# A change to a kernel

A Trainium2 kernel in raw Bass. Each change is traced through the code before it is run; then its result is given, and at the end why.

## The inputs

From the reference program:

~~~python
D_MODEL = 1024
BATCH = 1
SEQ = 2048
DEPTH = 1
CHUNK = 64
Q_BLOCK = 128
N_MIXERS = 3
D_FF = 4 * D_MODEL
EPS = 1e-6
A_HEADS = 8
A_HEAD_DIM = D_MODEL // (2 * A_HEADS)
A_V_DIM = 2 * A_HEAD_DIM
POOL_WINDOWS = (2, 4, 8, 16)
POOL_GROUP = D_MODEL // len(POOL_WINDOWS)
C_HEADS = 8
C_HEAD_DIM = D_MODEL // C_HEADS
C_KV_HEADS = 2
IDX_HEADS = 8
IDX_DIM = 64
TOPK_MAX = 256
C_SPLIT_SIZES = (C_HEADS * C_HEAD_DIM, C_KV_HEADS * C_HEAD_DIM, C_KV_HEADS * C_HEAD_DIM,
                 IDX_HEADS * IDX_DIM, IDX_DIM, IDX_HEADS)
C_IN = sum(C_SPLIT_SIZES)
kernel_name = "hybrid_diffattn_pool_dsa_trunk"
_drawn_inputs = setup_inputs
def setup_inputs(seed: int = 0) -> dict:
    key = jax.random.key(seed)
    ks = jax.random.split(key, 24)
    f32 = jnp.float32
    nA, nB, nC = _n_layers_of(0), _n_layers_of(1), _n_layers_of(2)
    def w(k, shape, fan_in, gain=1.0):
        return jax.random.normal(k, shape, f32) * (gain * fan_in ** -0.5)
    def g(k, shape):
        return 1.0 + 0.02 * jax.random.normal(k, shape, f32)
    def lam(k, shape):
        return 0.1 * jax.random.normal(k, shape, f32)
    return {
        "x": jax.random.normal(ks[0], (BATCH, SEQ, D_MODEL), f32),
        "norm1_g": g(ks[1], (DEPTH, D_MODEL)),
        "norm2_g": g(ks[2], (DEPTH, D_MODEL)),
        "a_w_in": w(ks[3], (nA, D_MODEL, 3 * D_MODEL), D_MODEL),
        "a_q_norm_g": g(ks[4], (nA, A_HEAD_DIM)),
        "a_k_norm_g": g(ks[5], (nA, A_HEAD_DIM)),
        "a_lambda_q1": lam(ks[6], (nA, A_HEAD_DIM)),
        "a_lambda_k1": lam(ks[7], (nA, A_HEAD_DIM)),
        "a_lambda_q2": lam(ks[8], (nA, A_HEAD_DIM)),
        "a_lambda_k2": lam(ks[9], (nA, A_HEAD_DIM)),
        "a_subln_g": g(ks[10], (nA, A_V_DIM)),
        "a_w_out": w(ks[11], (nA, A_HEADS * A_V_DIM, D_MODEL), A_HEADS * A_V_DIM, 0.5),
        "b_w_group": w(ks[12], (nB, len(POOL_WINDOWS), POOL_GROUP, POOL_GROUP), POOL_GROUP),
        "b_scale": g(ks[13], (nB, D_MODEL)),
        "c_w_in": w(ks[14], (nC, D_MODEL, C_IN), D_MODEL),
        "c_q_norm_g": g(ks[15], (nC, C_HEAD_DIM)),
        "c_k_norm_g": g(ks[16], (nC, C_HEAD_DIM)),
        "c_w_out": w(ks[17], (nC, C_HEADS * C_HEAD_DIM, D_MODEL), C_HEADS * C_HEAD_DIM, 0.5),
        "mlp_w1": w(ks[18], (DEPTH, D_MODEL, D_FF), D_MODEL),
        "mlp_w2": w(ks[19], (DEPTH, D_FF, D_MODEL), D_FF, 0.5),
    }
def setup_inputs(seed=0):
    import zlib
    import numpy as np
    out = dict(_drawn_inputs(seed))
    spreads = {}
    factors = {'norm1_g': 3.651,
     'norm2_g': 4.854,
     'a_q_norm_g': 7.743,
     'a_k_norm_g': 6.673,
     'a_lambda_q1': 5.427,
     'a_lambda_k2': 8.0,
     'a_subln_g': 6.43}
    for name, (base, spread) in spreads.items():
        noise = np.random.default_rng([zlib.crc32(name.encode()), seed]).standard_normal(out[name].shape)
        drawn = base * np.exp(spread * noise) if base else spread * noise
        out[name] = __import__('jax').numpy.asarray(drawn.astype(out[name].dtype))
    for name, factor in factors.items():
        out[name] = (out[name] * factor).astype(out[name].dtype)
    return out
~~~

## The kernel

This version passes the check below. Parts that the changes do not touch are left out, as marked.

~~~python
from contextlib import ExitStack
from dataclasses import dataclass
import concourse.bass as bass
from concourse import mybir
F32 = mybir.dt.float32
F32R = mybir.dt.float32r
BF16 = mybir.dt.bfloat16
ACT = mybir.ActivationFunctionType
ALU = mybir.AluOpType
AX = mybir.AxisListType
P = 128
S, D, DFF = 2048, 1024, 4096
H, DH = 8, 64
HD = 2 * DH
NT = S // P
KT = D // P
HALF = KT // 2
BANK = 512
TPB = BANK // P
EPS = 1e-6
SCALE = DH ** -0.5
LAMBDA_INIT = 0.2
MASKED = -1e30
# ... lines 24 to 29 stand in the diff
    return min(BANK, (t + 1) * P - bank * BANK)
def pieces_of(t, m):
    nb = banks_of(t)
    if nb == 1:
        return [(0, 1, 2 * m + t % 2)]
    if nb == 2:
        return [(0, 2, 2 * m)]
    if nb == 3:
        wide, narrow = (2, 0) if t % 2 else (0, 2)
        return [(2, 1, narrow + 1), (0, 2, wide)] if m else [(0, 2, wide), (2, 1, narrow)]
    return [(0, 2, 0), (2, 2, 2)]
def piece_keys(t, first, banks):
    return slice(first * BANK, min((first + banks) * BANK, (t + 1) * P))
def count_of(t):
# ... lines 44 to 78 stand in the diff
    return users
LAST_USERS = last_users()
def output_tile(h, j):
    return j - OUT0 if h == H - 1 else -2
def turn_order():
    order = [("qk", n) for n in range(NT - 1)]
# ... lines 85 to 100 stand in the diff
        order += [("o", t + 1, n) for n in range(2)] if t + 1 < NT else []
    return order
TURNS = {what: i for i, what in enumerate(turn_order())}
# ... lines 104 to 111 left out
    return range(2) if t % 2 == 0 else range(2, NP)
def stage_places():
# ... lines 114 to 126 stand in the diff
            group = (11, 12, 13, 14, 15)
        for o in made_with(t):
            place = group[order.get(group, 0) % len(group)]
            order[group] = order.get(group, 0) + 1
# ... lines 131 to 134 left out
Y_STAGE = {11: (4, 0), 12: (6, 0), 13: (4, 1), 14: (6, 1), 15: (2, 1)}
# ... lines 136 to 138 left out
def attention_engines(nc, ctx, x, norm1_g, w_in, q_g, k_g, lambdas, w_out, sub_g, norm2_g, o_dram, u_dram,
                      h_dram, u_ops, at, banks, mlp):
    def sb(name, shape, dt=F32):
        return ctx.enter_context(nc.sbuf_tensor(name, shape, dt))
    def sem(name):
        return ctx.enter_context(nc.semaphore(name))
# ... lines 145 to 162 left out
    xh = at("xh", [P, 2, D], F32, 172)
# ... lines 164 to 208 left out
    def stage(pair, o):
        place = STAGE[pair, o][0]
        if place < 8:
            cols = slice(place // 2 * BANK, (place // 2 + 1) * BANK)
# ... lines 213 to 215 left out
        first, half = Y_STAGE[place]
# ... lines 217 to 242 left out
    v_hi_set, v_lo_set, qk_normed, qk_turned = (
        sem("v_hi_set"), sem("v_lo_set"), sem("qk_normed"), sem("qk_turned"))
    q_hi_set, k_hi_set, q_lo_set, k_lo_set = (
        sem("q_hi_set"), sem("k_hi_set"), sem("q_lo_set"), sem("k_lo_set"))
    scored, piece_max, bias_set, exp_done = (
        sem("scored"), sem("piece_max"), sem("bias_set"), sem("exp_done"))
    mask_set = sem("mask_set")
    z_summed, z_inverted, c_set = sem("z_summed"), sem("z_inverted"), sem("c_set")
    combined = sem("combined")
    p_turned, pt_hi_set, pt_lo_set, pv_done = (
        sem("p_turned"), sem("pt_hi_set"), sem("pt_lo_set"), sem("pv_done"))
# ... lines 254 to 262 left out
    xr_loaded = [sem("xr_loaded0"), sem("xr_loaded1")]
    multiplied, h_set, h_squared = sem("multiplied"), sem("h_set"), sem("h_squared")
    h_var_set, h_rs_set, u2_normed, u2_turned = (
        sem("h_var_set"), sem("h_rs_set"), sem("u2_normed"), sem("u2_turned"))
    u2_hi_set, u2_lo_set, u2_kept, u2_sum_set = (
# ... lines 268 to 273 stand in the diff
        for n in pieces:
            if hp:
# ... lines 276 to 294 left out
    def pe_project(pe, n, half, quarters=(0, 1)):
# ... lines 296 to 315 left out
    def act_keep_qkv(act, n):
        act.wait_ge(proj_half, 2 * n + 2)
        if n >= 2:
            act.wait_ge(qk_normed, n - 1)
            act.wait_ge(v_lo_set, n - 1)
# ... lines 321 to 347 left out
    def act_v(act, n):
        hp, j = split(n)
        act.wait_ge(qkv_kept, n + 1)
        if hp >= 2:
            act.wait_ge(pv_done, (hp - 1) * GROUPS)
        act.activation(v_s[hp % 2][:, j, 0:HD], qkv[:, n % 2, 2 * HD:3 * HD], ACT.Copy).then_inc(v_hi_set, 1)
    def low_v(engine, n):
# ... lines 355 to 357 left out
        engine.tensor_tensor(v[:, j, HD:2 * HD], qkv[:, n % 2, 2 * HD:3 * HD],
                             v[:, j, 0:HD].bitcast(F32), ALU.subtract).then_inc(v_lo_set, 1)
    def slot_of(*what):
        return TURNS[what] % 2
    def wait_slot(pe, *what):
# ... lines 363 to 365 left out
        last = TURN_LIST[at - 2]
        if last[0] == "p":
            pe.wait_ge(pt_lo_set, group_count(last[1], last[2]))
# ... lines 369 to 372 left out
        else:
            pe.wait_ge(k_lo_set, last[1] + 1)
    def wait_rows_used(pe, t, n):
        pair = t // 2
        if t % 2 == 0:
            pe.wait_ge(u2_lo_set, NP * pair + n + 1)
            pe.wait_ge(u2_kept, 3 * pair + n + 1)
        elif n == 0:
            pe.wait_ge(u2_kept, 3 * pair + 3)
        else:
            pe.wait_ge(u2_sum_set, 4 * pair + 3)
# ... lines 384 to 393 left out
    def act_turned_qk(act, n):
# ... lines 395 to 397 left out
        if hp:
            act.wait_ge(scored, scores_through(n - NT))
        act.activation(q_hi[:, :, rows], turned(slot, 0), ACT.Copy, scale=g_q[:, :]).then_inc(q_hi_set, 1)
        act.activation(k_s[hp % 2][:, :, rows], turned(slot, 1), ACT.Copy).then_inc(k_hi_set, 1)
    def dve_turned_qk(dve, n):
# ... lines 403 to 406 left out
        dve.scalar_tensor_tensor(q_lo[:, :, rows], turned(slot, 0), g_q[:, :],
                                 q_hi[:, :, rows].bitcast(F32), ALU.mult, ALU.subtract)\
           .then_inc(q_lo_set, 1)
# ... lines 410 to 421 stand in the diff
                pe.wait_ge(exp_done, max(piece_count(*user) for user in LAST_USERS[a, m, k]))
            for bank in range(first, first + banks):
                at, width = place + bank - first, bank_width(t, bank)
                keys = slice(bank * BANK, bank * BANK + width)
                masked = bank == banks_of(t) - 1 and not own_mask(t)
                if masked:
                    pe.matmul(scores[:, at, width - DH:width], mask_l[:, :], mask_r[:, :],
                              start=True, stop=False, skip_group_check=True)
                pe.matmul(scores[:, at, 0:width], q_hi[:, m, rows], k_s[h % 2][:, m, keys],
                          start=not masked, stop=False, skip_group_check=True)
                last = pe.matmul(scores[:, at, 0:width], q_lo[:, m, rows], k_s[h % 2][:, m, keys],
# ... lines 433 to 439 stand in the diff
        dve.wait_ge(scored, piece_count(a, m, k))
        if own_mask(t):
            dve.memset(scores[0:DH, place + banks - 1, bank_width(t, banks - 1) - DH:bank_width(t, banks - 1)],
                       MASKED).then_inc(mask_set, 1)
            dve.wait_ge(mask_set, masks_through(a, m))
        if np == 1:
            dve.tensor_reduce(bias[:, par, m:m + 1], piece, AX.X, ALU.max, negate=True).then_inc(bias_set, 1)
            return
        dve.tensor_reduce(mx[:, m, k:k + 1], piece, AX.X, ALU.max).then_inc(piece_max, 1)
        if k == np - 1:
            dve.wait_ge(piece_max, wide_count(a, m, k))
# ... lines 451 to 457 stand in the diff
                act.wait_ge(u_normed, NT)
                act.wait_ge(u_turned, NT)
            if m == 0 and a >= 2:
                act.wait_ge(p_turned, groups_through(a - 2))
# ... lines 462 to 468 stand in the diff
        dst = (p_all[:, par, :] if m == 0 else p1)[:, keys]
        act.activation(dst, flat[:, place * BANK:place * BANK + keys.stop - keys.start], ACT.Exp,
# ... lines 471 to 477 stand in the diff
            if a >= 2:
                dve.wait_ge(z_inverted, a - 1)
            zs = z[:, par, :]
            dve.tensor_reduce(zs, z_part[:, par, :, 0:np], AX.X, ALU.add).then_inc(z_summed, 1)
# ... lines 482 to 484 left out
        dve.reciprocal(rz[:, par, :], zs).then_inc(z_inverted, 1)
# ... lines 486 to 489 left out
        cols = slice(0, (t + 1) * P)
        dve.scalar_tensor_tensor(p_all[:, par, cols], p1[:, cols], neg_c[:, par:par + 1],
                                 p_all[:, par, cols], ALU.mult, ALU.add).then_inc(combined, 1)
    def pe_turn_p(pe, a, n):
# ... lines 494 to 523 stand in the diff
            pe.matmul(o_acc[:, 0:2 * HD], pt_hi[:, g % 2, c * P:(c + 1) * P], v, start=(n == 0 and c == 0),
                      stop=False, skip_group_check=True)
            last = pe.matmul(o_acc[:, 0:HD], pt_lo[:, g % 2, c * P:(c + 1) * P], v[:, 0:HD], start=False,
                             stop=(n == nb - 1 and c == tiles - 1), skip_group_check=True)
        last.then_inc(pv_done, 1)
    def act_output_low(act, a):
        par = a % 2
        act.wait_ge(pv_done, groups_through(a))
# ... lines 532 to 534 left out
    def dve_output(dve, a):
        par = a % 2
        dve.wait_ge(o_low_set, a + 1)
        if a >= 2:
            dve.wait_ge(o_stored[par], 16 * (a // 2))
        dve.scalar_tensor_tensor(o_sum[:, par, :], o_acc[:, 0:HD], rz[:, par, 0:1], o_tmp[:, par, :],
                                 ALU.mult, ALU.add).then_inc(o_summed, 1)
    def act_square_output(act, a):
        par = a % 2
        act.wait_ge(o_summed, a + 1)
        act.activation(o_tmp[:, par, :], o_sum[:, par, :], ACT.Square, scale=HD ** -0.5,
                       accum_out=o_ss[:, par:par + 1]).then_inc(o_squared, 1)
    def pool_output(pool, a):
        par = a % 2
# ... lines 549 to 554 left out
    def act_norm_output(act, a):
        par = a % 2
        act.wait_ge(o_rs_set, a + 1)
# ... lines 558 to 564 stand in the diff
    def load_u(sp, n):
# ... lines 566 to 570 left out
    def high_w_out(act, kt):
        if kt == 0:
            act.wait_ge(proj_half, 2 * ALL)
        act.wait_ge(w_out_loaded[kt // HALF], 16 * HALF)
        act.activation(w_out_hi[:, kt, :], w_out_raw[:, kt, :], ACT.Copy).then_inc(w_out_hi_set, 1)
    def low_w_out(engine, kt):
        engine.wait_ge(w_out_hi_set, kt + 1)
        engine.tensor_tensor(w_out_lo[:, kt, :], w_out_raw[:, kt, :], w_out_hi[:, kt, :].bitcast(F32),
                             ALU.subtract).then_inc(w_out_lo_set, 1)
    def o_row(t):
        return p_all[:, 0, 0:D] if t == NT - 1 else o_in
    def load_o(sp, t):
        if t == 0:
            for n in range(4):
                sp.wait_ge(w_lo_set[n], H)
            sp.wait_ge(proj_half, 2 * ALL)
            sp.dma_start(g2_row[:, :], norm2_g.to_broadcast([P, D])).then_inc(g2_loaded, 16)
        elif t < NT - 1:
            sp.wait_ge(o_turned, 2 * t)
        else:
            sp.wait_ge(p_turned, groups_through(ALL - 2))
# ... lines 592 to 604 stand in the diff
    def store_u2(sp, t):
        pair = t // 2
        for o in made_with(t):
            sp.wait_ge(u2_lo_set, NP * pair + o + 1)
            factor = u_ops[pair // 4, FACTORS.index(MADE[o])].rearrange("k p i c -> i p k c")
            sp.dma_start(factor[pair % 4], stage(pair, o).bitcast(F32)).then_inc(u2_stored[STAGE[pair, o][0]], 16)
    def pe_turn_o(pe, t):
        if t == NT - 1:
            pe.wait_ge(o_last_loaded, 16)
        else:
            pe.wait_ge(o_loaded, 16 * (t + 1))
        for n in range(2):
            wait_slot(pe, "o", t, n)
            for c in range(HALF):
                kt = n * HALF + c
                rows = o_row(t)[:, kt * P:(kt + 1) * P]
                if t >= NT - 2 and kt == KT - 1:
                    pe.wait_ge(o_normed, ALL - NT + t + 1)
                    rows = o_sum[:, t % 2, :]
                last = pe.transpose(turn[:, slot_of("o", t, n), c * P:(c + 1) * P], rows, ident[:, :])
            last.then_inc(o_turned, 1)
    def act_turned_o(act, t):
        for n in range(2):
            act.wait_ge(o_turned, 2 * t + n + 1)
            if t >= 2:
                act.wait_ge(multiplied, 2 * (t - 1))
            act.activation(ot_hi[:, t % 2, n * BANK:(n + 1) * BANK], turn[:, slot_of("o", t, n), :], ACT.Copy,
                           scale=g_o[:, :]).then_inc(ot_hi_set, 1)
    def dve_turned_o(dve, t):
        for n in range(2):
            dve.wait_ge(ot_hi_set, 2 * t + n + 1)
            cols = slice(n * BANK, (n + 1) * BANK)
            dve.scalar_tensor_tensor(ot_lo[:, t % 2, cols], turn[:, slot_of("o", t, n), :], g_o[:, :],
                                     ot_hi[:, t % 2, cols].bitcast(F32), ALU.mult, ALU.subtract)\
               .then_inc(ot_lo_set, 1)
    def product_bank(t, d):
        return proj if t <= NT - OUT0 else scores[:, 2 * (t % 2) + d, :]
    def pe_product(pe, t, d, parts=(0, 1)):
        if parts[0] == 0:
            if d == 0:
                pe.wait_ge(ot_lo_set, 2 * t + 2)
                pe.wait_ge(w_out_lo_set, KT)
            if t == 0 and d == 0:
                pe.wait_ge(qkv_kept, ALL)
            elif t <= NT - OUT0:
                pe.wait_ge(h_set, 2 * t + d)
            elif t <= NT - OUT0 + 2:
                pe.wait_ge(exp_done, scores_through(ALL - 1))
            else:
                pe.wait_ge(h_set, 2 * (t - 2) + d + 1)
        cols = slice(d * BANK, (d + 1) * BANK)
        for part in parts:
            for kt in range(part * HALF, part * HALF + HALF):
                for o, w in ((ot_hi, w_out_hi), (ot_hi, w_out_lo), (ot_lo, w_out_hi)):
                    last = pe.matmul(product_bank(t, d)[:, 0:BANK], o[:, t % 2, kt * P:(kt + 1) * P], w[:, kt, cols],
                                     start=(kt == 0 and o is ot_hi and w is w_out_hi),
                                     stop=(kt == KT - 1 and o is ot_lo))
        if parts[-1] == 1:
            last.then_inc(multiplied, 1)
    def dve_residual(dve, t, d):
        part = xh[:, t % 2, d * BANK:(d + 1) * BANK]
        dve.wait_ge(multiplied, 2 * t + d + 1)
        dve.wait_ge(xr_loaded[t % 2], 16 * (t // 2 + 1))
        dve.tensor_tensor(part, product_bank(t, d)[:, 0:BANK], part, ALU.add).then_inc(h_set, 1)
    def act_square_h(act, t):
        act.wait_ge(h_set, 2 * t + 2)
        if t:
            act.wait_ge(u2_turned, 2 * t)
        if t >= 2:
            act.wait_ge(h_var_set, t - 1)
        act.activation(u2_nat[:, :], xh[:, t % 2, :], ACT.Square, scale=D ** -0.5,
                       accum_out=h_ss[:, t % 2:t % 2 + 1]).then_inc(h_squared, 1)
    def pool_factor_h(pool, t):
        par = t % 2
        pool.wait_ge(h_squared, t + 1)
        pool.tensor_tensor(h_var[:, par:par + 1], h_ss[:, par:par + 1], eps[:, :], ALU.add).then_inc(h_var_set, 1)
# ... lines 681 to 685 left out
    def dve_norm_u2(dve, t):
        dve.wait_ge(h_rs_set, t + 1)
        if t == 0:
            dve.wait_ge(g2_loaded, 16)
        dve.scalar_tensor_tensor(u2_nat[:, :], xh[:, t % 2, :], h_rs[:, t % 2:t % 2 + 1], g2_row[:, :],
                                 ALU.mult, ALU.mult).then_inc(u2_normed, 1)
    def u2_bank(t, n):
        return scores[:, n, :] if t == NT - 1 else turn[:, slot_of("u", t, n), :]
    def pe_turn_u2(pe, t):
# ... lines 695 to 697 left out
        for n in range(2):
            if t < NT - 1:
                wait_slot(pe, "u", t, n)
            for c in range(HALF):
                kt = n * HALF + c
# ... lines 703 to 707 left out
    def act_factor(act, t, o):
        pair = t // 2
        place, uses = STAGE[pair, o]
        sums = {"s3": 1, "s2": 2, "s1": 3, "s4": 4}
# ... lines 712 to 714 left out
        if name in sums:
            act.wait_ge(u2_sum_set, 4 * pair + sums[name])
        else:
            act.wait_ge(u2_turned, 2 * t + (1 if name == "a11" else 2))
            if name == "a22":
                act.wait_ge(u2_sum_set, 4 * pair + sums["s2"])
# ... lines 721 to 730 stand in the diff
    def act_keep_u2(act, t, n):
        pair = t // 2
        if t == 0 and n == 0:
            act.wait_ge(qk_normed, ALL)
            act.wait_ge(v_lo_set, ALL)
            act.wait_ge(qk_var_set, ALL)
        elif n == 0:
            act.wait_ge(u2_lo_set, NP * pair)
# ... lines 739 to 754 left out
    def low_factor(dve, t, o):
        pair = t // 2
# ... lines 757 to 759 left out
        dve.wait_ge(u2_hi_set, NP * pair + o + 1)
        dve.tensor_tensor(staged(pair, o, 1), by_k(row), staged(pair, o, 0).bitcast(F32), ALU.subtract)\
           .then_inc(u2_lo_set, 1)
    def dve_turned_u2(dve, t):
        pair = t // 2
# ... lines 765 to 769 left out
        dve.wait_ge(u2_kept, 3 * pair + 2)
        dve.wait_ge(u2_lo_set, NP * pair + 2)
# ... lines 772 to 775 left out
        dve.wait_ge(u2_sum_set, 4 * pair + 1)
# ... lines 777 to 779 left out
        dve.wait_ge(u2_kept, 3 * pair + 3)
        dve.tensor_tensor(sum_row, u2_bank(t, 1), sum_row, ALU.add).then_inc(u2_sum_set, 1)
        dve.wait_ge(u2_sum_set, 4 * pair + 2)
# ... lines 783 to 799 left out
    def sync(sp):
# ... lines 801 to 822 left out
        for a in range(ALL):
# ... lines 824 to 828 left out
            if h == H - 1 and j < 2:
                if j == 0:
                    sp.wait_ge(scored, scores_through(a - 1))
                else:
                    sp.wait_ge(pv_done, groups_through(a - 2))
# ... lines 834 to 847 left out
        for t in range(NT - OUT0, NT):
# ... lines 849 to 855 left out
            if t == NT - 3:
                sp.wait_ge(pv_done, groups_through(ALL - 1))
                mlp.load_first_w1(sp)
            store_u2(sp, t - 1)
            if t == NT - 3:
                sp.wait_ge(scored, scores_through(ALL - 1))
# ... lines 862 to 871 left out
        for place in (1, 3, 5, 7):
# ... lines 873 to 875 left out
        for par in range(2):
            sp.wait_ge(o_stored[par], 16 * (ALL // 2 - 1))
    def gpsimd(pool):
# ... lines 879 to 898 left out
        for j in range(NT):
# ... lines 900 to 904 left out
            pool_norm_qk(pool, j)
# ... lines 906 to 928 stand in the diff
                low_weights(pool, h + 2, 1)
# ... lines 930 to 932 left out
                low_v(pool, n)
# ... lines 934 to 943 stand in the diff
            pool_factor_h(pool, t)
# ... lines 945 to 947 left out
    def scalar(act):
# ... lines 949 to 987 left out
        def first_step(a, n, nb):
# ... lines 989 to 998 left out
            if n < ALL:
                act_keep_qkv(act, n)
                act_square_qk(act, n)
# ... lines 1002 to 1010 stand in the diff
            act_exp(act, a, 0, 0)
# ... lines 1012 to 1026 left out
            if n - 1 < ALL:
                act_turned_qk(act, n - 1)
# ... lines 1029 to 1037 stand in the diff
                act_square_h(act, t)
# ... lines 1039 to 1052 stand in the diff
            if j == NT - 1 and h + 2 < H:
                act_split_weights(act, h + 2, (0, 1))
# ... lines 1055 to 1064 left out
                act_turned_p(act, a - 1, 3)
            if n < ALL:
# ... lines 1067 to 1073 stand in the diff
            if j == NT - 1 and h + 2 < H:
                act_split_weights(act, h + 2, (2, 3))
# ... lines 1076 to 1085 stand in the diff
        act_output_low(act, ALL - 2)
# ... lines 1087 to 1093 stand in the diff
        act_turned_o(act, t + 1)
        act_output_low(act, ALL - 1)
        act_square_output(act, ALL - 1)
        act_square_h(act, t)
# ... lines 1098 to 1106 left out
    def vector(dve):
# ... lines 1108 to 1158 left out
        dve.wait_ge(lam_step, 4)
        def first_step(a, n, nb):
            dve_combine(dve, a - 1)
            dve_max(dve, a, 0, 0)
            dve_max(dve, a, 1, 0)
            dve_turned_p(dve, a - 1, 0)
            dve_output(dve, a - 2)
            for g in range(1, nb):
                dve_turned_p(dve, a - 1, g)
            dve_combine(dve, a)
            dve_output(dve, a - 1)
            if n < ALL:
# ... lines 1171 to 1176 stand in the diff
            dve_max(dve, a, 1, 0)
            for g in range(nb):
# ... lines 1179 to 1196 left out
            if t >= 0:
                dve_norm_u2(dve, t)
        def big_step(a, n, nb):
            h, j = split(a)
# ... lines 1201 to 1207 stand in the diff
                dve_residual(dve, t, 0)
            if t >= 1:
# ... lines 1210 to 1216 left out
                dve_turned_p(dve, a - 1, 1)
            if t >= 0:
# ... lines 1219 to 1225 stand in the diff
            if n < ALL:
                dve_sum_qk(dve, n)
# ... lines 1228 to 1237 stand in the diff
        dve_output(dve, ALL - 2)
        dve_combine(dve, ALL - 1)
# ... lines 1240 to 1246 stand in the diff
        dve_turned_o(dve, t + 1)
        dve_output(dve, ALL - 1)
        dve_norm_u2(dve, t)
# ... lines 1250 to 1257 left out
    def tensor(pe):
# ... lines 1259 to 1268 left out
        for j in range(NT):
# ... lines 1270 to 1272 left out
            pe_project(pe, j, 1)
            if j:
# ... lines 1275 to 1290 stand in the diff
            pe_values(pe, a - 1, 1)
            if n < ALL:
                pe_project(pe, n, 1, (0,))
            pe_turn_p(pe, a - 1, 3)
# ... lines 1295 to 1303 stand in the diff
            pe_scores(pe, a, 1)
            if a:
                pe_turn_p(pe, a - 1, 0)
# ... lines 1307 to 1320 left out
            for g in range(nb):
                pe_values(pe, a - 1, g)
            if t >= -1:
                pe_turn_o(pe, t + 1)
        def big_step(a, n, nb):
# ... lines 1326 to 1332 stand in the diff
                pe_project(pe, n, 0)
# ... lines 1334 to 1348 left out
            if t >= 0:
                pe_product(pe, t, 1, (1,))
            for g in range(late_values(a - 1)[0]):
# ... lines 1352 to 1364 stand in the diff
        last = ALL - 1
        for g in late_values(last - 1):
            pe_values(pe, last - 1, g)
# ... lines 1368 to 1370 left out
        pe_turn_p(pe, last, 0)
        pe_turn_p(pe, last, 1)
        pe_product(pe, t, 1, (0,))
# ... lines 1374 to 1384 stand in the diff
            pe_product(pe, t, 1, (0,))
            if t + 1 < NT:
                pe_turn_o(pe, t + 1)
            pe_product(pe, t, 1, (1,))
    last = LastTile(
        turn=lambda pe: pe_turn_u2(pe, NT - 1), wait_rows=lambda engine: engine.wait_ge(u2_lo_set, NP * (NT // 2)),
        act_turned=lambda act: act_turned_u2(act, NT - 1), act_sums=lambda act: act_sums_u2(act, NT - 1),
        dve_turned=lambda dve: dve_turned_u2(dve, NT - 1), dve_sums=lambda dve: dve_sums_u2(dve, NT - 1),
        store=lambda sp: store_u2(sp, NT - 1), all_multiplied=lambda engine: engine.wait_ge(multiplied, 2 * NT),
        wait_normed=lambda engine: engine.wait_ge(u2_normed, NT), wait_turned=lambda engine: engine.wait_ge(u2_turned, 2 * NT),
# ... lines 1395 to 1433 left out
class Mlp:
    def __init__(self, nc, ctx, at, u_ops, w1):
        def sem(name):
            return ctx.enter_context(nc.semaphore(name))
        self.rows = ctx.enter_context(nc.sbuf_tensor("rows", [P, 6 * HD + 4 * (DH + 1)], F32))
# ... lines 1439 to 1467 left out
def mlp_engines(nc, ctx, h_dram, w1, w2, out, at, banks, mlp, last_tile):
    def sem(name):
        return ctx.enter_context(nc.semaphore(name))
# ... lines 1471 to 1552 left out
    def sync(sp):
        def at(value):
            return value if isinstance(value, int) else sp.snap(value)
        def quarter(rows, c, q, tiles):
            th, dh = q
            return rows_of[rows][c, th][:, tiles, dh * BANK:(dh + 1) * BANK]
        def store_y(c, q):
            th, dh = q
# ... lines 1561 to 1567 stand in the diff
            th, dh = q
            if c:
                sp.wait_ge(y_stored[q], 32 * c)
            sp.dma_start(y[:, th * TPB:(th + 1) * TPB, dh * BANK:(dh + 1) * BANK], quarter(0, c, q, slice(0, TPB)))\
              .then_inc(y_loaded[q], 16)
        def loads(b, it, chunk, first):
# ... lines 1574 to 1596 left out
            for n in range(NP, 2 * NP):
                sp.wait_ge(u_used, it * 2 * NP + n - NP + 1)
                mlp.load_u(sp, chunk, n)
                if static(it, 0) and n == NP + 4:
                    last_tile.all_multiplied(sp)
                    last_tile.wait_normed(sp)
                    for par in range(2):
                        sp.wait_ge(last_tile.h_stored[par], 16 * (NT // 2))
# ... lines 1605 to 1650 left out
    def scalar(act):
# ... lines 1652 to 1683 left out
        def keep(it, p, place, func=ACT.Copy):
            wait_product(act, it, p)
            wait(act, a_lo_set, it * NP)
            act.activation(place, banks[:, UP_BANKS[p]:UP_BANKS[p] + 2, :], func).then_inc(kept_set, 1)
# ... lines 1688 to 1741 left out
    def vector(dve):
# ... lines 1743 to 1750 left out
        def put_together(it, kept, p, place):
            dve.wait_ge(kept_set, it * 4 + kept)
            dve.wait_ge(u_used, it * 2 * NP + 2 * p + 2)
            dve.tensor_tensor(place, banks[:, UP_BANKS[p]:UP_BANKS[p] + 2, :], place, ALU.add).then_inc(summed_set, 1)
        def add(it, p, half):
            th, dh = QUARTER_OF_Y[p]
            tiles = slice(th * TPB + 2 * half, th * TPB + 2 * half + 2)
# ... lines 1758 to 1873 left out
def build_program(nc, x, norm1_g, norm2_g, a_w_in, a_q_norm_g, a_k_norm_g, a_lambda_q1, a_lambda_k1,
                  a_lambda_q2, a_lambda_k2, a_subln_g, a_w_out, mlp_w1, mlp_w2, out):
    scratch = nc.dram_tensor("rows_scratch", [2, S, D], F32).ap()
    h_dram, o_dram = scratch[0], scratch[1]
# ... lines 1878 to 1881 left out
    with ExitStack() as ctx:
        ctx.enter_context(nc.sbuf_tensor("place", [P, PLACE * 256], F32))
        def at(name, shape, dt, kb):
            return nc.alloc_sbuf_tensor_at(name, shape, dt, offset=base + kb * 1024)
        banks = ctx.enter_context(nc.psum_tensor("banks", [P, 8, BANK], F32))
# ... lines 1887 to 1915 left out
def kernel(**inputs):
# ... lines 1917 to 1921 left out
    for name in _INS:
        a = _np.ascontiguousarray(inputs[name])
        arrays[f"in_{name}"] = a
        args.append(nc.dram_tensor(f"in_{name}", a.shape, mybir.dt.from_np(a.dtype), kind="ExternalInput").ap())
# ... lines 1926 to 1929 left out
~~~

## The check

Each version is built for the chip and then run in the instruction-level simulator with its race detector on. The run must end, and the outputs must be finite and agree with the reference within bounds. A version can fail by a data race, a semaphore race, a deadlock, NaN or inf, wrong values, a read of memory that it has not written, or a refusal by the build. The simulator fills memory that was never written with NaN and refuses most reads of bytes that still belong to an earlier tile. The race detector takes semaphore waits and drains, with what follows from them, as order. Queue order serves between TensorE's matmuls and transposes, except in the row-tile case below; on another engine it does not order a compute instruction's write after an earlier compute instruction's read, whatever the distance. It also counts as data races, when nothing orders them, two engines on one PSUM bank and 32-partition quadrant, reads included; two matmuls from different row tiles of one tiling mode into one bank and quadrant; and two Pool instructions in which different Q7 cores both read or both write the same 16 partitions, the cores being counted from each operand's start partition. A wait on an engine's compute instruction covers its earlier compute instructions. Most reads of SBUF or PSUM bytes last written under another tensor's name are refused, padding included.

## Change 1, to the kernel above

~~~diff
--- before.py
+++ after.py
@@ -24,6 +24,18 @@
 US = 4
 BIG = 8
 OUT0 = 4
+FIRST = 12
+def tile_of(a):
+    h, j = a // NT, a % NT
+    return (j + FIRST) % NT if h == H - 1 else j
+def step_of(t):
+    return (H - 1) * NT + (t - FIRST) % NT
+def real_tile(t):
+    return (t + FIRST) % NT
+def is_big(a):
+    return tile_of(a) >= BIG
+def behind_big(a):
+    return a > 0 and is_big(a - 1)
 def banks_of(t):
     return t // TPB + 1
 def bank_width(t, bank):
@@ -44,35 +56,40 @@
     return len(pieces_of(t, 0))
 def own_mask(t):
     return banks_of(t) <= 2
+def sums_of(count):
+    sums = [0]
+    for a in range(H * NT):
+        sums.append(sums[-1] + count(tile_of(a)))
+    return sums
+GROUPS = sum(banks_of(t) for t in range(NT))
+MASKS_TO = sums_of(lambda t: int(own_mask(t)))
+GROUPS_TO = sums_of(banks_of)
+PIECES_TO = sums_of(count_of)
+WIDE_TO = sums_of(lambda t: count_of(t) if count_of(t) > 1 else 0)
+SUMS_TO = sums_of(lambda t: int(count_of(t) > 1))
 def masks_through(a, m):
-    h, t = a // NT, a % NT
-    return 2 * (h * sum(own_mask(i) for i in range(NT)) + sum(own_mask(i) for i in range(t))) + m + 1
-GROUPS = sum(banks_of(t) for t in range(NT))
-PIECES = sum(count_of(t) for t in range(NT))
-WIDE = sum(count_of(t) for t in range(NT) if count_of(t) > 1)
+    return 2 * MASKS_TO[a] + m + 1
 def split(a):
     return a // NT, a % NT
+def split_step(a):
+    return a // NT, tile_of(a)
 def group_count(a, n):
-    h, t = split(a)
-    return h * GROUPS + sum(banks_of(i) for i in range(t)) + n + 1
+    return GROUPS_TO[a] + n + 1
 def groups_through(a):
-    return group_count(a, banks_of(a % NT) - 1)
+    return GROUPS_TO[a + 1]
 def piece_count(a, m, k):
-    h, t = split(a)
-    return 2 * (h * PIECES + sum(count_of(i) for i in range(t))) + m * count_of(t) + k + 1
+    return 2 * PIECES_TO[a] + m * count_of(tile_of(a)) + k + 1
 def scores_through(a):
-    return piece_count(a, 1, count_of(a % NT) - 1)
+    return 2 * PIECES_TO[a + 1]
 def wide_count(a, m, k):
-    h, t = split(a)
-    return 2 * (h * WIDE + sum(count_of(i) for i in range(t) if count_of(i) > 1)) + m * count_of(t) + k + 1
+    return 2 * WIDE_TO[a] + m * count_of(tile_of(a)) + k + 1
 def sums_through(a):
-    h, t = split(a)
-    return h * sum(count_of(i) > 1 for i in range(NT)) + sum(count_of(i) > 1 for i in range(t + 1))
+    return SUMS_TO[a + 1]
 def last_users():
     users, held = {}, {}
     for a in range(H * NT):
         for m in range(2):
-            for k, (first, banks, place) in enumerate(pieces_of(a % NT, m)):
+            for k, (first, banks, place) in enumerate(pieces_of(tile_of(a), m)):
                 users[a, m, k] = [held[b] for b in range(place, place + banks) if b in held]
                 for b in range(place, place + banks):
                     held[b] = (a, m, k)
@@ -85,16 +102,16 @@
     for a in range(H * NT):
         h, j = split(a)
         qk = [("qk", a + NT - 1)] if a + NT - 1 < H * NT else []
-        p = [("p", a - 1, n) for n in range(banks_of((a - 1) % NT))] if a else []
+        p = [("p", a - 1, n) for n in range(banks_of(tile_of(a - 1)))] if a else []
         t = output_tile(h, j)
         u = [("u", t - 1, n) for n in range(2)] if t >= 1 else []
         o = [("o", t + 1, n) for n in range(2)] if t >= -1 else []
-        if j >= BIG:
+        if is_big(a):
             order += qk + u + p + o
         else:
             order += p[:1] + p[1:2] + u + p[2:] + qk + o
     order += [("u", NT - OUT0 - 1, n) for n in range(2)]
-    order += [("p", H * NT - 1, n) for n in range(banks_of(NT - 1))]
+    order += [("p", H * NT - 1, n) for n in range(banks_of(tile_of(H * NT - 1)))]
     order += [("o", NT - OUT0 + 1, n) for n in range(2)]
     for t in range(NT - OUT0 + 1, NT):
         order += [("u", t - 1, n) for n in range(2)]
@@ -114,13 +131,13 @@
     used, order, places = {}, {}, {}
     for t in range(NT):
         if t < 3:
-            group = (0, 1, 8, 9, 10)
+            group = (6, 7, 8, 9, 10)
         elif t < 7:
-            group = (0, 1, 2, 3)
+            group = (6, 7, 0, 1)
         elif t < NT - OUT0:
-            group = (0, 1, 2, 3, 4, 5)
+            group = (6, 7, 0, 1, 2, 3)
         elif t < NT - 2:
-            group = (6, 7, 0, 1, 2, 3, 4, 5)
+            group = (4, 5, 6, 7, 0, 1, 2, 3)
         elif t < NT - 1:
             group = (3, 5)
         else:
@@ -268,6 +285,7 @@
         sem("u2_hi_set"), sem("u2_lo_set"), sem("u2_kept"), sem("u2_sum_set"))
     h_stored = [sem("h_stored0"), sem("h_stored1")]
     u2_stored = [sem(f"u2_stored{n}") for n in range(16)]
+    W_OUT_SPLIT = {1: (0, 1, 2), 2: (3, 4, 5), 3: (6, 7)}
     w_view = w_in.rearrange("(kt p) (s c) -> p kt s c", p=P, s=3)
     ALL = H * NT
     def load_weights(engine, hp, pieces):
@@ -410,12 +428,12 @@
         dve.tensor_tensor(k[low, :, rows], turned(slot, 1, low), k[low, :, rows].bitcast(F32), ALU.subtract)\
            .then_inc(k_lo_set, 1)
     def pe_scores(pe, a, m):
-        h, t = split(a)
+        h, t = split_step(a)
         if m == 0:
             if a == 0:
                 pe.wait_ge(u_lo_set, NT)
-            pe.wait_ge(k_lo_set, a + 1)
-            pe.wait_ge(q_lo_set, a + 1)
+            pe.wait_ge(k_lo_set, h * NT + t + 1)
+            pe.wait_ge(q_lo_set, h * NT + t + 1)
         rows = slice(t * P, (t + 1) * P)
         for k, (first, banks, place) in enumerate(pieces_of(t, m)):
             if LAST_USERS[a, m, k]:
@@ -433,7 +451,7 @@
                                  start=False, stop=True, skip_group_check=True)
             last.then_inc(scored, 1)
     def dve_max(dve, a, m, k):
-        t, par, np = a % NT, a % 2, count_of(a % NT)
+        t, par, np = tile_of(a), a % 2, count_of(tile_of(a))
         first, banks, place = pieces_of(t, m)[k]
         keys = piece_keys(t, first, banks)
         piece = flat[:, place * BANK:place * BANK + keys.stop - keys.start]
@@ -451,7 +469,7 @@
             dve.tensor_reduce(bias[:, par, m:m + 1], mx[:, m, 0:np], AX.X, ALU.max, negate=True)\
                .then_inc(bias_set, 1)
     def act_exp(act, a, m, k):
-        t, par = a % NT, a % 2
+        t, par = tile_of(a), a % 2
         if k == 0:
             act.wait_ge(bias_set, 2 * a + m + 1)
             if a == 0 and m == 0:
@@ -462,7 +480,7 @@
             if m == 1 and a:
                 act.wait_ge(combined, a)
             for tile, plane, place in ((BIG, 0, 8), (BIG, 1, 10), (BIG + 1, 0, 9)):
-                if a == ALL - NT + tile and m == plane:
+                if a == step_of(tile) and m == plane:
                     act.wait_ge(u2_stored[place], 16 * STAGED[place])
         first, banks, place = pieces_of(t, m)[k]
         keys = piece_keys(t, first, banks)
@@ -471,7 +489,7 @@
                        bias=bias[:, par, m:m + 1],
                        accum_out=z_part[:, par, m, k:k + 1]).then_inc(exp_done, 1)
     def dve_combine(dve, a):
-        t, par, np = a % NT, a % 2, count_of(a % NT)
+        t, par, np = tile_of(a), a % 2, count_of(tile_of(a))
         dve.wait_ge(exp_done, piece_count(a, 1, np - 1))
         zs = z_part[:, par, :, 0]
         if np > 1:
@@ -494,30 +512,30 @@
         if n == 0:
             pe.wait_ge(combined, a + 1)
         wait_slot(pe, "p", a, n)
-        for c in range(bank_width(a % NT, n) // P):
+        for c in range(bank_width(tile_of(a), n) // P):
             at = n * BANK + c * P
             last = pe.transpose(turn[:, slot_of("p", a, n), c * P:(c + 1) * P], p_all[:, a % 2, at:at + P],
                                 ident[:, :])
         last.then_inc(p_turned, 1)
     def act_turned_p(act, a, n):
-        g, width = group_count(a, n), bank_width(a % NT, n)
+        g, width = group_count(a, n), bank_width(tile_of(a), n)
         act.wait_ge(p_turned, g)
         if g > 2:
             act.wait_ge(pv_done, g - 2)
         act.activation(pt_hi[:, g % 2, 0:width], turn[:, slot_of("p", a, n), 0:width], ACT.Copy)\
            .then_inc(pt_hi_set, 1)
     def dve_turned_p(dve, a, n):
-        g, width = group_count(a, n), bank_width(a % NT, n)
+        g, width = group_count(a, n), bank_width(tile_of(a), n)
         dve.wait_ge(pt_hi_set, g)
         dve.tensor_tensor(pt_lo[:, g % 2, 0:width], turn[:, slot_of("p", a, n), 0:width],
                           pt_hi[:, g % 2, 0:width].bitcast(F32), ALU.subtract).then_inc(pt_lo_set, 1)
     def pe_values(pe, a, n):
-        h, t = split(a)
+        h, t = split_step(a)
         g, nb, tiles = group_count(a, n), banks_of(t), bank_width(t, n) // P
         if n == 0 and a:
             pe.wait_ge(o_summed, a)
         if n == nb - 1:
-            pe.wait_ge(v_lo_set, a + 1)
+            pe.wait_ge(v_lo_set, h * NT + t + 1)
         pe.wait_ge(pt_lo_set, g)
         for c in range(tiles):
             v = v_s[h % 2][:, n * TPB + c, :]
@@ -558,7 +576,7 @@
         act.activation(o_sum[:, par, :], o_sum[:, par, :], ACT.Copy, scale=o_rs[:, par:par + 1])\
            .then_inc(o_normed, 1)
     def store_output(sp, a):
-        h, t = split(a)
+        h, t = split_step(a)
         sp.wait_ge(o_normed, a + 1)
         sp.dma_start(o_dram[t * P:(t + 1) * P, h * HD:(h + 1) * HD], o_sum[:, a % 2, :])\
           .then_inc(o_stored[a % 2], 16)
@@ -592,13 +610,14 @@
         a = ALL - NT + t if t < NT - 2 else ALL - 2 * NT + t
         cols = slice(0, D if t < NT - 2 else D - HD)
         sp.wait_ge(o_stored[a % 2], 16 * (a // 2 + 1))
-        sp.dma_start(o_row(t)[:, cols], o_dram[t * P:(t + 1) * P, cols])\
+        rows_at = slice(real_tile(t) * P, (real_tile(t) + 1) * P)
+        sp.dma_start(o_row(t)[:, cols], o_dram[rows_at, cols])\
           .then_inc(o_last_loaded if t == NT - 1 else o_loaded, 16)
     def load_x(sp, t):
         if t >= 2:
             sp.wait_ge(h_stored[t % 2], 16 * (t // 2))
             sp.wait_ge(u2_normed, t - 1)
-        sp.dma_start(xh[:, t % 2, :], x[t * P:(t + 1) * P, :]).then_inc(xr_loaded[t % 2], 16)
+        sp.dma_start(xh[:, t % 2, :], x[real_tile(t) * P:(real_tile(t) + 1) * P, :]).then_inc(xr_loaded[t % 2], 16)
     def store_h(sp, t):
         sp.wait_ge(h_set, 2 * t + 2)
         sp.dma_start(h_dram[t * P:(t + 1) * P, :], xh[:, t % 2, :]).then_inc(h_stored[t % 2], 16)
@@ -721,10 +740,10 @@
         if uses:
             act.wait_ge(u2_stored[place], 16 * uses)
         elif place < 8:
-            act.wait_ge(scored, scores_through(ALL - NT + TPB * (place // 2 + 1) - 1))
+            act.wait_ge(scored, scores_through(step_of(TPB * (place // 2 + 1) - 1)))
         elif place < 11:
-            act.wait_ge(p_turned, groups_through(ALL - NT - 1))
-            act.wait_ge(combined, ALL - NT)
+            act.wait_ge(p_turned, groups_through(step_of(NT - 1)))
+            act.wait_ge(combined, step_of(NT - 1) + 1)
         else:
             act.wait_ge(multiplied, 2 * NT)
         act.activation(staged(pair, o, 0), by_k(row), ACT.Copy).then_inc(u2_hi_set, 1)
@@ -906,23 +925,20 @@
             low_v(pool, j)
         def small_step(a, n):
             h, j = split(a)
-            if j == 0 and a:
+            if behind_big(a):
                 pool_output(pool, a - 2)
                 pool_output(pool, a - 1)
             if n < ALL:
                 pool_factor_qk(pool, n)
                 pool_norm_qk(pool, n)
                 low_v(pool, n)
-            if j:
+            if a and not behind_big(a):
                 pool_output(pool, a - 1)
-            if h == H - 1 and j <= 3:
-                low_w_out(pool, 2 * j)
-                low_w_out(pool, 2 * j + 1)
             if output_tile(h, j) >= 0:
                 pool_factor_h(pool, output_tile(h, j))
         def big_step(a, n):
             h, j = split(a)
-            if j > BIG:
+            if behind_big(a):
                 pool_output(pool, a - 2)
             if j == NT - 1 and h + 2 < H:
                 low_weights(pool, h + 2, 0)
@@ -934,10 +950,13 @@
             if j == NT - 1 and h + 2 < H:
                 low_weights(pool, h + 2, 2)
                 low_weights(pool, h + 2, 3)
+            if h == H - 1 and j in W_OUT_SPLIT:
+                for kt in W_OUT_SPLIT[j]:
+                    low_w_out(pool, kt)
             if output_tile(h, j) >= 0:
                 pool_factor_h(pool, output_tile(h, j))
         for a in range(ALL):
-            (big_step if a % NT >= BIG else small_step)(a, a + NT)
+            (big_step if is_big(a) else small_step)(a, a + NT)
         pool_output(pool, ALL - 2)
         pool_output(pool, ALL - 1)
         for t in range(NT - OUT0, NT - 1):
@@ -1002,9 +1021,11 @@
                 act_v(act, n)
             if n - 1 < ALL:
                 act_turned_qk(act, n - 1)
-            if n >= ALL:
-                high_w_out(act, 0)
-                high_w_out(act, 1)
+            t = output_tile(*split(a))
+            if t >= -1:
+                act_turned_o(act, t + 1)
+            if t >= 0:
+                act_square_h(act, t)
         def small_step(a, n, nb):
             h, j = split(a)
             t = output_tile(h, j)
@@ -1029,9 +1050,6 @@
             if a:
                 act_output_low(act, a - 1)
                 act_square_output(act, a - 1)
-            if h == H - 1 and 1 <= j <= 3:
-                high_w_out(act, 2 * j)
-                high_w_out(act, 2 * j + 1)
             if t >= -1:
                 act_turned_o(act, t + 1)
             if t >= 0:
@@ -1039,14 +1057,14 @@
         def big_step(a, n, nb):
             h, j = split(a)
             t = output_tile(h, j)
-            np = count_of(j)
-            if j > BIG:
+            np = count_of(tile_of(a))
+            if behind_big(a):
                 act_output_low(act, a - 2)
             for k in range(np):
                 act_exp(act, a, 0, k)
             if n - 1 < ALL:
                 act_turned_qk(act, n - 1)
-            if j > BIG:
+            if behind_big(a):
                 act_square_output(act, a - 2)
             if t >= 1:
                 act_turned_u2(act, t - 1)
@@ -1067,7 +1085,10 @@
                 act_square_qk(act, n)
                 act_v(act, n)
             act_norm_output(act, a - 2)
-            if t >= 0:
+            if h == H - 1 and j in W_OUT_SPLIT:
+                for kt in W_OUT_SPLIT[j]:
+                    high_w_out(act, kt)
+            if t >= -1:
                 act_turned_o(act, t + 1)
             if t >= 1:
                 act_sums_u2(act, t - 1)
@@ -1076,10 +1097,10 @@
             if t >= 0:
                 act_square_h(act, t)
         for a in range(ALL):
-            nb = banks_of((a - 1) % NT) if a else 0
-            if a % NT >= BIG:
+            nb = banks_of(tile_of(a - 1)) if a else 0
+            if is_big(a):
                 big_step(a, a + NT, nb)
-            elif a and a % NT == 0:
+            elif behind_big(a):
                 first_step(a, a + NT, nb)
             else:
                 small_step(a, a + NT, nb)
@@ -1087,7 +1108,7 @@
         act_square_output(act, ALL - 2)
         t = NT - OUT0
         act_turned_u2(act, t - 1)
-        for g in range(4):
+        for g in range(banks_of(tile_of(ALL - 1))):
             act_turned_p(act, ALL - 1, g)
         act_norm_output(act, ALL - 2)
         act_sums_u2(act, t - 1)
@@ -1171,6 +1192,14 @@
                 dve_sum_qk(dve, n)
             if n - 1 < ALL:
                 dve_turned_qk(dve, n - 1)
+            t = output_tile(*split(a))
+            if t >= 0:
+                dve_residual(dve, t, 0)
+                dve_residual(dve, t, 1)
+            if t >= -1:
+                dve_turned_o(dve, t + 1)
+            if t >= 0:
+                dve_norm_u2(dve, t)
         def small_step(a, n, nb):
             t = output_tile(*split(a))
             dve_max(dve, a, 0, 0)
@@ -1201,7 +1230,7 @@
             t = output_tile(h, j)
             for k in range(2):
                 dve_max(dve, a, 0, k)
-            if j > BIG:
+            if behind_big(a):
                 dve_output(dve, a - 2)
                 dve_combine(dve, a - 1)
             if t >= 0:
@@ -1219,7 +1248,7 @@
                 dve_residual(dve, t, 1)
             for g in range(2, nb):
                 dve_turned_p(dve, a - 1, g)
-            if t >= 0:
+            if t >= -1:
                 dve_turned_o(dve, t + 1)
             if t >= 1:
                 dve_sums_u2(dve, t - 1)
@@ -1228,10 +1257,10 @@
             if t >= 0:
                 dve_norm_u2(dve, t)
         for a in range(ALL):
-            nb = banks_of((a - 1) % NT) if a else 0
-            if a % NT >= BIG:
+            nb = banks_of(tile_of(a - 1)) if a else 0
+            if is_big(a):
                 big_step(a, a + NT, nb)
-            elif a and a % NT == 0:
+            elif behind_big(a):
                 first_step(a, a + NT, nb)
             else:
                 small_step(a, a + NT, nb)
@@ -1240,7 +1269,7 @@
         t = NT - OUT0
         dve_residual(dve, t, 0)
         dve_turned_u2(dve, t - 1)
-        for n in range(4):
+        for n in range(banks_of(tile_of(ALL - 1))):
             dve_turned_p(dve, ALL - 1, n)
         dve_sums_u2(dve, t - 1)
         dve_residual(dve, t, 1)
@@ -1275,16 +1304,19 @@
                 pe_turn_qk(pe, j - 1)
         pe.wait_ge(consts_set, 4)
         def late_values(a):
-            nb = banks_of(a % NT)
+            nb = banks_of(tile_of(a))
             return range(nb - (2 if nb == TPB else 1), nb)
         def first_step(a, n, nb):
             pe_scores(pe, a, 0)
             pe_scores(pe, a, 1)
             for g in late_values(a - 2):
                 pe_values(pe, a - 2, g)
+            t = output_tile(*split(a))
             if n < ALL:
                 pe_project(pe, n, 0)
             pe_turn_p(pe, a - 1, 0)
+            if t >= 0:
+                pe_product(pe, t, 0)
             pe_turn_p(pe, a - 1, 1)
             pe_values(pe, a - 1, 0)
             pe_turn_p(pe, a - 1, 2)
@@ -1295,9 +1327,13 @@
             pe_values(pe, a - 1, 2)
             if n < ALL:
                 pe_project(pe, n, 1, (1,))
+            if t >= 0:
+                pe_product(pe, t, 1)
             pe_values(pe, a - 1, 3)
             if n - 1 < ALL:
                 pe_turn_qk(pe, n - 1)
+            if t >= -1:
+                pe_turn_o(pe, t + 1)
         def small_step(a, n, nb):
             t = output_tile(*split(a))
             pe_scores(pe, a, 0)
@@ -1326,7 +1362,7 @@
             h, j = split(a)
             t = output_tile(h, j)
             pe_scores(pe, a, 0)
-            if j > BIG:
+            if behind_big(a):
                 for g in late_values(a - 2):
                     pe_values(pe, a - 2, g)
             if n < ALL:
@@ -1352,13 +1388,13 @@
                 pe_values(pe, a - 1, g)
                 if g + 2 < nb:
                     pe_turn_p(pe, a - 1, g + 2)
-            if t >= 0:
+            if t >= -1:
                 pe_turn_o(pe, t + 1)
         for a in range(ALL):
-            nb = banks_of((a - 1) % NT) if a else 0
-            if a % NT >= BIG:
+            nb = banks_of(tile_of(a - 1)) if a else 0
+            if is_big(a):
                 big_step(a, a + NT, nb)
-            elif a and a % NT == 0:
+            elif behind_big(a):
                 first_step(a, a + NT, nb)
             else:
                 small_step(a, a + NT, nb)
@@ -1374,11 +1410,9 @@
         pe_values(pe, last, 0)
         pe_turn_p(pe, last, 2)
         pe_values(pe, last, 1)
-        pe_turn_p(pe, last, 3)
         pe_product(pe, t, 1, (1,))
         pe_values(pe, last, 2)
         pe_turn_o(pe, t + 1)
-        pe_values(pe, last, 3)
         for t in range(NT - OUT0 + 1, NT):
             pe_product(pe, t, 0)
             pe_turn_u2(pe, t - 1)
@@ -1561,7 +1595,9 @@
             for half in range(2):
                 tiles = slice(2 * half, 2 * half + 2)
                 sp.wait_ge(y_added, ((c + 1) * NB - 1) * ADDS + 2 * LAST_ADDED[q] + half + 1)
-                sp.dma_start(quarter(1, c, q, tiles),
+                pair = (c * TPB + 2 * half + FIRST // 2) % (NT // 2)
+                out_tiles = slice(pair % TPB, pair % TPB + 2)
+                sp.dma_start(quarter(1, pair // TPB, q, out_tiles),
                              y[:, th * TPB + 2 * half:th * TPB + 2 * half + 2, dh * BANK:(dh + 1) * BANK])\
                   .then_inc(y_stored[q], 16)
         def load_y(c, q):
~~~

### Trace

**Step 1. The diff, hunk by hunk.**
- Header: `FIRST = 12`, `tile_of`, `step_of`, `real_tile`, `is_big`, `behind_big`. The last head visits its tiles in another order.
- Counters: prefix sums replace the closed forms behind `scored`, `pv_done`, `p_turned`, `mask_set` and `piece_max`.
- `LAST_USERS` and `turn_order` follow `tile_of`; `stage_places` gets other groups.
- `W_OUT_SPLIT` moves the w_out split to j = 1..3 of the last head, inside big steps.
- `pe_scores`, `dve_max`, `act_exp`, `dve_combine`, the P turns, `pe_values` and `store_output` use the permuted tile, with `k_lo_set`, `q_lo_set` and `v_lo_set` thresholds by tile.
- `load_o` and `load_x` read the rows of `real_tile(t)`; `act_factor` has new wait thresholds.
- Pool, Activation, Vector and Tensor step functions: `j > BIG` becomes `behind_big(a)`, `first_step` gains output-tile work, and `t >= 0` becomes `t >= -1` for the o turn in `big_step`.
- Tail: the last P has three groups instead of four.
- `store_y`: output tiles are rotated by pair.

**Step 2. Order of the last head.** ALL = 128. For a = 112..115, `tile_of` gives 12, 13, 14, 15. For a = 116..123 it gives 0..7, and for a = 124..127 it gives 8..11. `step_of(12)` = 112, `step_of(0)` = 116, `step_of(15)` = 115. For earlier heads `tile_of(a)` = a % 16. The dispatch is therefore `big_step` for 112..115, `first_step` for 116 (tile 0, with tile 15 before it), `small_step` for 117..123 and `big_step` for 124..127. `output_tile(7, j)` = j - 4, so t = -1 at a = 115, t = 0 at a = 116 and t = 11 at a = 127.

**Step 3. Are K, Q and V of head 7 ready for tile 12 at a = 112?** `pe_scores` waits for `k_lo_set` at 7·16 + 12 + 1 = 125. Step a turns qk number a + 15, so step 111 has turned number 126 and the count reaches 127. Tile 14 at a = 114 needs 127. Tile 15 at a = 115 needs 128, whose turn (number 127) is scheduled in step 112. `v_lo_set` needs 128 at most, and step 111 makes number 127. These waits are met.

**Step 4. Counters.** `groups_through(a)` = `GROUPS_TO[a + 1]`. One head has 4·(1+2+3+4) = 40 groups. `GROUPS_TO[112]` = 280, and tiles 12..15 add 16, so `GROUPS_TO[116]` = 296. `group_count(115, 3)` = 292 + 3 + 1 = 296, which equals `groups_through(115)`. The parity g % 2 continues consistently.

**Step 5. Step 115.** Here t = -1, so `pe_turn_o(0)`, `act_turned_o(0)` and `dve_turned_o(0)` run through the changed `t >= -1` guards. `load_o(0)` needs `o_stored[0]` at 16·57, which is the store of a = 112. Its norm is in step 114. The w_out halves are split at j = 1, 2, 3 as 3 + 3 + 2 = 8 pieces, so `w_out_lo_set` can reach 8. The exact place of `load_o(0)` in the sync stream is left out.

**Step 6. Step 116 on TensorE, with nb = 4 and t = 0.** The order in the edited `first_step` is:
- scores(116, 0) and (116, 1), then late values of 114
- turn_p(115, 0), then `pe_product(pe, 0, 0)`
- turn_p(115, 1), values(115, 0), turn_p(115, 2), and so on to values(115, 2)
- `if t >= 0: pe_product(pe, t, 1)`
- `pe_values(pe, a - 1, 3)`, then `pe_turn_o(pe, 1)`

Product (0, 0) takes the `t == 0 and d == 0` branch and waits for `qkv_kept` at 128, `ot_lo_set` at 2 and `w_out_lo_set` at 8. None of these depends on step 116.

Product (0, 1) takes `elif t <= NT - OUT0: pe.wait_ge(h_set, 2 * t + d)`, which is `h_set >= 1`. Both products use `proj`, hence the wait. Who raises `h_set` to 1?

**Step 7. Follow `h_set`.** The printed increment is in `dve_residual(dve, t, d)`, and the first one is (0, 0). On Vector, `first_step(116)` now runs, in order: combine(115), two maxima, turned_p(115, 0), output(114), turned_p(115, 1..3), combine(116), `dve_output(dve, a - 1)` = output(115), and only then `dve_residual(dve, t, 0)`. No earlier step has t >= 0.

`dve_output(115)` begins with `dve.wait_ge(o_low_set, a + 1)`, which is 116. That is the signal of `act_output_low(115)`, whose first line is `act.wait_ge(pv_done, groups_through(a))`, which is 296. The increment line of `act_output_low` is left out, but its start cannot precede that wait.

`pv_done` is raised once per `pe_values`, and its 296th increment is `pe_values(115, 3)`. That call stands directly behind product (0, 1) on TensorE.

**Step 8. Is there an escape from the cycle?** TensorE waits for `h_set` 1. Vector stands in front of that residual, waiting for `o_low_set` 116. Activation waits for `pv_done` 296. TensorE gives that count only after its own `h_set` wait.

Could the queue let values(115, 3) pass? The `wait_ge` stands on the TensorE stream before it. The Trainium skill's TensorE page says that matmuls stay in program order and that only LDWEIGHTS is pulled ahead. Could `pv_done` be 296 already? Before values(115, 3) only 295 groups have been multiplied. Could `groups_through(115)` count fewer? Step 4 gives 296. The cycle is closed on every schedule.

**Step 9. Does `small_step` share the shape?** At a = 117 the preceding tile is 0 and its values are finished by `pe_values(pe, a - 1, g)` in the loop. The printed part does not show where product (t, 1) stands there. The run never reaches it.

**Step 10. Faults that could be met before step 116.** Steps 112..115 are big steps with t < 0, of the kind earlier heads run at j = 9..15. `TURNS` uses `is_big(a)` with the same order. Staging waits of places 8..10 now ask for `groups_through(115)` and `combined` 116, which is after the last use of the wide columns by tiles 12..15. The score places wait for `step_of(3)` = 119 for bank 0, `step_of(7)` = 123 for bank 1, `step_of(11)` = 127 for bank 2 and `step_of(15)` = 115 for bank 3. That fits the new first group (6, 7, ...), in bank 3. The offsets of `xh` and of the w_out arrays against buffers still live in 112..115 are mostly left out, so an earlier overlap cannot be shown from the printed lines.

**Step 11. Remaining places.** The tail: tile 11 has 3 banks, so turn_p 0..2 and values 0..2 match `TURNS`. `store_y`: c = 0, half = 0 gives pair 6, chunk 1, tiles 2..3, which are rows of tiles 12 to 15 under the pair layout. c = 0, half = 1 gives pair (2 + 6) % 8 = 0. The use of `pair % TPB` with slices of two is plausible for pairs 0, 2, 4, 6 and does not affect the forecast.

**Step 12. Weighing.** The certain fault is the three-engine cycle in step 116: product (0, 1) before values(115, 3) on TensorE, against output(115) before residual (0, 0) on Vector. Nothing printed fails before it. The forecast is that the run stops there with TensorE, Activation and Vector waiting on each other.

Verdict before the run: it deadlocks (chance of passing: 3 in 100).

### Result

The version deadlocked.

~~~text
DeadlockException: Deadlock detected!
simulate(): machine quiescent with 51 timeline(s) still parked — deadlock:
  core 0 I-13215: parked on SemWait { wait: SyncWait { sync_type: semaphore, id: 172, ant_name: Some("o_low_set"), wait_mode: sem_ge_imm, wait_value: Some(116), wait_reg: None }, receive_overhead_ns: 11 }
  core 0 I-24866: parked on SemWait { wait: SyncWait { sync_type: semaphore, id: 193, ant_name: Some("h_set"), wait_mode: sem_ge_imm, wait_value: Some(1), wait_reg: None }, receive_overhead_ns: 29 }
~~~

## Trying a fix

Steps 6 to 8 found this: `o_low_set` 116 is Vector's `dve_output(115)`, and `h_set` 1 is the wait of product (0, 1). Moving that product behind `pe_values(pe, a - 1, 3)` lets `pv_done` reach 296 first and breaks the cycle while keeping the added output work.

~~~diff
--- before.py
+++ after.py
@@ -1328,7 +1328,7 @@
             if n < ALL:
                 pe_project(pe, n, 1, (1,))
+            pe_values(pe, a - 1, 3)
             if t >= 0:
                 pe_product(pe, t, 1)
-            pe_values(pe, a - 1, 3)
             if n - 1 < ALL:
                 pe_turn_qk(pe, n - 1)
~~~

Values (115, 3) no longer stand behind `h_set`, so output(115) and residual (0, 0) can finish before product (0, 1), and the turn order stays unchanged. No count or space changes. The permuted head was never run past this point; left-out buffer offsets and the sync stream may hide a race or another cycle, which keeps the chance moderate. Chance of passing: 62 in 100.

The patched version passed the check.

The pass confirms that the cycle is gone and that no other fault shows in the check; the patched version was not run on a chip. The patch cures the fault and keeps all of the change's work. TensorE now waits at `h_set` with values (115, 3) already issued. By the printed lines, placing residual (0, 0) ahead of output(115) on Vector could break the cycle as well. Parts of Activation's order and of the sync stream that it would rest on are left out.

## Why change 1 failed

The rule comes from the code: a wait must not precede, on its queue, the work that its own increment needs. Before the change `first_step` had no products or residuals, because the last head's first step came before any output tile, so these lines could not form the cycle. A chip would hang too (not run), because by the skill pages VectorE and ScalarE are strict FIFO and TensorE's matmuls keep program order.

The trace in hindsight. The forecast before the first run was right, and steps 6 to 8 decided it. Step 7 rested on the left-out increment of `act_output_low`, which the message supports. Step 5 left open where `load_o(0)` stands, and step 10 left open an overlap of `xh` or the w_out arrays. Step 9 left open product (t, 1) in `small_step`, and step 11 called the `store_y` rotation only plausible. The patched version keeps those lines and passes, so in the simulator none of these doubts is a fault; on a chip they are not run.

To carry over. When tile work is added to a step function on several engines, take each new wait on any of their queues and find the call on another queue that raises its semaphore. Then follow that call's own waits and every wait ahead of it until each is met or leads back to work queued behind the first wait.
